# Two-layer network with four parallel sequence mixers, adaptive normalisation and gated FFN

A Trainium2 kernel in Tile, and a series of changes to it. Each change is traced through the code, then its result is given.

The kernel keeps the sixteen 128-row tiles of `x` resident in SBUF and runs two layers over them, each a mixer and a gated FFN that add back into the stream through `add_to_stream`. Weights arrive in the order of `weight_items` on the SP queue, are split by `_split` into a high and a low float32r part, and `product` adds three matmuls per weight block into a PSUM bank. `ada` computes the modulation columns in `self.mod` on VectorE, a number of items at a time between the projections, and `norm` combines them with the factor that `rstd` derives from the squares gathered by `square`. Scratch tiles come from pools with a fixed number of slots per tag, and the framework's dependency tracking places the waits between engines.

## The inputs

The reference program's inputs, by name, type and shape:

~~~text
x: float32 [1, 256, 2048]
c: float32 [1, 2048]
w_in: float32 [2, 2048, 5392]
b_in: float32 [2, 5392]
w_out: float32 [2, 2048, 2048]
norm_mix_g: float32 [2, 2048]
norm_ffn_g: float32 [2, 2048]
ada_w: float32 [2, 2048, 12288]
ada_b: float32 [2, 12288]
lru_conv_w: float32 [2, 4, 512]
lru_conv_b: float32 [2, 512]
lru_wa: float32 [2, 2, 8, 64, 64]
lru_ba: float32 [2, 2, 512]
lru_wx: float32 [2, 2, 8, 64, 64]
lru_bx: float32 [2, 2, 512]
lru_lambda: float32 [2, 2, 512]
att_q_norm_g: float32 [2, 64]
att_k_norm_g: float32 [2, 64]
hy_conv_w: float32 [2, 3, 1536]
hy_conv_b: float32 [2, 1536]
hy_w1: float32 [2, 17, 64]
hy_b1: float32 [2, 64]
hy_w2: float32 [2, 64, 64]
hy_b2: float32 [2, 64]
hy_w3: float32 [2, 64, 2048]
hy_sin_freq: float32 [2, 64]
hy_decay: float32 [2, 2048]
hy_skip: float32 [2, 2, 512]
ml_norm_g: float32 [2, 512]
ffn_w1: float32 [2, 2048, 5632]
ffn_w3: float32 [2, 2048, 5632]
ffn_w2: float32 [2, 5632, 2048]
final_g: float32 [2048]
~~~

## The kernel

This version passes the check below. Parts that the changes do not touch are left out, as marked.

~~~python
import math
from contextlib import ExitStack
import numpy as np
import concourse.bacc as bacc
import concourse.bass as bass
import concourse.tile as tile
from concourse import mybir
from concourse.bass_utils import run_bass_kernel_spmd
F32 = mybir.dt.float32
F32R = mybir.dt.float32r
AF = mybir.ActivationFunctionType
ALU = mybir.AluOpType
AX = mybir.AxisListType
PSUM = bass.MemoryType.PSUM
P = 128
DEPTH = 2
D = 2048
T = 256
KT = D // P
DFF = 5632
FB = DFF // P
EPS = 1e-6
PARTS = ((0, 15), (15, 30), (30, 44))
BIG = 1e30
_W = dict(b_in=43, nmix=16, nffn=16, ada_b=96, lcw=16, lcb=4, lba=8, lbx=8, lam=8, qg=1, kg=1,
          hcw=36, hcb=12, skip=8, mlg=4, hb1=1, hb2=1, hsf=1, fin=16)
COL = {}
_o = 0
for _n, _k in _W.items():
    COL[_n] = _o
    _o += _k
NPAR = _o
_A_X, _A_G, _B_Q, _B_K, _B_V, _C_U, _D_Q, _D_K, _D_V, _D_O, _GATES = (
    0, 512, 1024, 1536, 1664, 1792, 3328, 3840, 4352, 4864, 5376)
def _in_columns():
    c = np.arange(P)
    blocks = []
    for half in range(2):
        for part in range(3):
            for i in range(2):
                blocks.append(_C_U + part * 512 + (half * 2 + i) * P + c)
    for base in (_D_Q, _D_K, _D_V):
        blocks += [base + i * P + c for i in range(4)]
    for i in range(4):
        blocks.append(np.concatenate([_B_Q + 64 * i + np.arange(64), _B_Q + 64 * (i + 4) + np.arange(64)]))
    blocks += [_B_K + c, _B_V + c]
    blocks += [_A_X + i * P + c for i in range(4)]
    blocks += [_D_O + i * P + c for i in range(4)]
    blocks += [_A_G + i * P + c for i in range(4)]
    return np.stack(blocks)
IN_BLOCKS = _in_columns()
GATE_ROWS = np.concatenate([np.arange(4), 32 + np.arange(4), 64 + np.arange(4), 96 + np.arange(4)])
GATE_COLS = np.concatenate([_GATES + np.arange(4), _GATES + 8 + np.arange(4),
                            _GATES + 4 + np.arange(4), _GATES + 12 + np.arange(4)])
def _out_rows():
    r = [1024 + np.arange(1024)]
    for i in range(4):
        r += [512 + 64 * i + np.arange(64), 512 + 64 * (i + 4) + np.arange(64)]
    return np.concatenate(r + [np.arange(512)])
OUT_ROWS = _out_rows()
def _constants():
    f = np.float32
    c = {}
    c["ident"] = np.eye(P, dtype=f)
    misc = np.zeros((P, 16), f)
    misc[:, 0] = 1.0
    misc[:64, 1] = 1.0
    misc[64:, 2] = 1.0
    misc[1:, 3] = 1.0
    pos = np.arange(T, dtype=f)
    t = pos / f(T - 1)
    misc[:, 4] = -t[:P]
    misc[:, 5] = -t[P:]
    misc[:, 6:8] = -0.5
    misc[1:, 8] = -1.0
    misc[:, 9] = -1.0
    c["misc"] = misc
    s = np.arange(P)
    mask = np.zeros((P, 512), f)
    mask[:, :128] = np.where(s[:, None] <= s[None, :], 0, -BIG)
    mask[:, 384:] = np.where(s[:, None] >= s[None, :], 0, -BIG)
    c["mask"] = mask
    inv = (10000.0 ** (-np.arange(0, 32, 2, dtype=f) / f(32))).astype(f)
    row = np.repeat(np.arange(T // 64, dtype=f), 64)
    col = np.tile(np.arange(64, dtype=f), T // 64)
    rope = np.zeros((P, 512), f)
    perm = np.zeros((P, P), f)
    for p in range(P):
        d = p % 64
        ang = (row if d < 32 else col) * inv[d % 16]
        rope[p, :T] = np.cos(ang)
        rope[p, T:] = np.sin(ang)
        if d % 32 < 16:
            perm[p + 16, p] = -1.0
        else:
            perm[p - 16, p] = 1.0
    c["rope"] = rope
# ... lines 98 to 133 left out
def _layout(i):
    a = {k: np.asarray(v) for k, v in i.items()}
    o = {}
    o["xT"] = a["x"][0].T.reshape(KT, P, T).transpose(1, 0, 2)
    o["c"] = a["c"]
    win = a["w_in"]
    sel = win[:, :, IN_BLOCKS.reshape(-1)].reshape(DEPTH, KT, P, 21, 256)
    o["w_in"] = sel.transpose(0, 3, 2, 1, 4)
    gate = np.zeros((DEPTH, D, P), win.dtype)
    gate[:, :, GATE_ROWS] = win[:, :, GATE_COLS]
    o["w_gate"] = gate.reshape(DEPTH, KT, P, P).transpose(0, 2, 1, 3)
    o["w_out"] = a["w_out"][:, OUT_ROWS].reshape(DEPTH, KT, P, 8, 256).transpose(0, 3, 2, 1, 4)
    w13 = np.stack([a["ffn_w1"], a["ffn_w3"]], axis=2).reshape(DEPTH, KT, P, 2, FB, P)
    o["w13"] = w13.transpose(0, 4, 2, 1, 3, 5).reshape(DEPTH, FB, P, KT, 256)
    o["w2"] = a["ffn_w2"].reshape(DEPTH, FB, P, 8, 256).transpose(0, 3, 2, 1, 4)
    o["ada"] = a["ada_w"].transpose(0, 2, 1).reshape(DEPTH, 96, P, D)
    def cols(v):
        return v.reshape(-1, P).T
    par = np.zeros((P, DEPTH, NPAR), np.float32)
    for l in range(DEPTH):
        def put(name, v):
            par[:v.shape[0], l, COL[name]:COL[name] + v.shape[1]] = v
# ... lines 156 to 160 left out
        put("nffn", cols(a["norm_ffn_g"][l]))
        put("ada_b", cols(a["ada_b"][l]))
        put("lcw", cols(a["lru_conv_w"][l]))
        put("lcb", cols(a["lru_conv_b"][l]))
# ... lines 165 to 167 left out
        put("qg", np.tile(a["att_q_norm_g"][l], 2)[:, None])
        put("kg", np.tile(a["att_k_norm_g"][l], 2)[:, None])
# ... lines 170 to 178 left out
    lg = np.zeros((DEPTH, P, 2, 2, 4, P), np.float32)
    for k, name in enumerate(("lru_wa", "lru_wx")):
        w = a[name]
        for b in range(8):
# ... lines 183 to 192 left out
LEAD = 3
class Net:
    NRAW, NHL, NADA = 5, 3, 2
    BUFS = dict(h=16, y=16, p=8, s=11, e=5)
    TAGS = dict(h="h", hw="h", dec="h", w3="h", pl="h",
# ... lines 198 to 202 left out
    def __init__(self, ctx, tc, d):
# ... lines 204 to 207 left out
        self.cp = e(tc.tile_pool(name="cp", bufs=1))
        self.wp = e(tc.tile_pool(name="wp", bufs=self.NHL))
        self.sp = e(tc.tile_pool(name="sp", bufs=1))
        self.tp = e(tc.tile_pool(name="tp", bufs=5))
        self.yp = e(tc.tile_pool(name="yp", bufs=12))
        self.pa = e(tc.tile_pool(name="pa", bufs=3, space=PSUM))
        self.pm = e(tc.tile_pool(name="pm", bufs=5, space=PSUM))
        nc = self.nc
        self.par = self.cp.tile([P, DEPTH, NPAR], F32, name="par")
        nc.sync.dma_start(self.par, d["par"])
        self.ident = self.cp.tile([P, P], F32, name="ident")
        nc.sync.dma_start(self.ident, d["k_ident"])
        self.misc = self.cp.tile([P, 16], F32, name="misc")
        nc.sync.dma_start(self.misc, d["k_misc"])
        self.one = self.misc[:, 0:1]
    def nm(self, s):
        self.n += 1
        return f"{s}_{self.n}"
    def slot(self, s, dt=F32):
        tag = self.TAGS[s]
        return self.sp.tile([P, 512], dt, tag=tag, name=self.nm(s), bufs=self.BUFS[tag])
    def tmp(self, s, tag="tmp"):
        return self.tp.tile([P, T], F32, tag=tag, name=self.nm(s))
    def mtmp(self, s):
        return self.tmp(s, "mtmp")
    def tiny(self, n, s="v", tag="tiny"):
        t = self.yp.tile([P, 20], F32, tag=tag, name=self.nm(s))
        return t[:, :n]
    def bank(self, s="m"):
        return self.pm.tile([P, 512], F32, tag="m", name=self.nm(s))
    def pc(self, l, name, i=0, n=1):
        c = COL[name] + i
        return self.par[:, l, c:c + n]
    def load(self, dst, src):
        if self.last is None:
            self.nc.sync.dma_start(dst, src)
        else:
            with self.tc.issue_after(self.last):
                self.nc.sync.dma_start(dst, src)
    def weights(self, items):
        self.items = items
        self.n_dma = self.n_split = self.n_use = 0
        self.raw, self.hl = {}, {}
    def _load(self):
        ap, n = self.items[self.n_dma]
        t = self.wp.tile([P, 1024], F32, tag="raw", name=self.nm("raw"), bufs=self.NRAW)
        self.last = self.nc.sync.dma_start(t[:, :n], ap).ins
        self.raw[self.n_dma] = t
        self.n_dma += 1
    def _split(self):
        k = self.n_split
        n = self.items[k][1]
        t = self.raw.pop(k)
        hi = self.wp.tile([P, 1024], F32R, tag="hi", name=self.nm("hi"))
        lo = self.wp.tile([P, 1024], F32R, tag="lo", name=self.nm("lo"))
        self.nc.scalar.activation(hi[:, :n], t[:, :n], AF.Copy)
        self.nc.vector.tensor_tensor(lo[:, :n], t[:, :n], hi[:, :n].bitcast(F32), ALU.subtract)
        self.hl[k] = (hi, lo)
        self.n_split += 1
    def next_weights(self):
        k = self.n_use
        while self.n_dma < min(len(self.items), k + self.NRAW):
            self._load()
        while self.n_split < min(len(self.items), k + self.NHL):
            self._split()
        self.n_use += 1
        return self.hl.pop(k)
    def abank(self):
        return self.pa.tile([P, 512], F32, tag="a", name=self.nm("a"))
    def product(self, banks, acts, m):
        mm = self.nc.tensor.matmul
        nk = len(acts)
        per = 8 // m
        for done in range(0, nk, per):
            for ps in banks:
                hi, lo = self.next_weights()
                for i in range(min(per, nk - done)):
                    a = acts[done + i]
                    for b in range(m):
                        o = ps[:, b * T:(b + 1) * T]
                        c = slice((i * m + b) * P, (i * m + b + 1) * P)
                        first = done + i == 0
                        last = done + i == nk - 1
                        mm(o, hi[:, c], a[:, :T], start=first and b == 0, stop=False, skip_group_check=True)
                        mm(o, hi[:, c], a[:, T:], start=False, stop=False, skip_group_check=True)
                        mm(o, lo[:, c], a[:, :T], start=False, stop=last, skip_group_check=True)
    def products(self, n, lead, acts):
        banks = [self.abank() for _ in range(lead)]
        self.product(banks, acts, 2)
        yield from banks
        for _ in range(n - lead):
            ps = self.abank()
            self.product([ps], acts, 2)
            yield ps
    def split(self, dst, src):
        self.nc.scalar.activation(dst[:, :T], src, AF.Copy)
        self.nc.vector.tensor_tensor(dst[:, T:], src, dst[:, :T].bitcast(F32), ALU.subtract)
    def ada_init(self, order):
        nc = self.nc
        self.cb = self.cp.tile([P, D], F32, name="cb")
        nc.sync.dma_start(self.cb, self.d["c"].to_broadcast([P, D]))
        nc.scalar.activation(self.cb, self.cb, AF.Silu)
        self.mod = [self.cp.tile([P, 96], F32, name=f"mod{l}") for l in range(DEPTH)]
        self.acc = [self.cp.tile([P, 96, 2], F32, name=f"acc{l}") for l in range(DEPTH)]
        self.ada_items = [(l, b, h) for l, b in order for h in range(2)]
        self.ada_at = 0
        self.ada_left = 0.0
    def ada(self, n):
        nc = self.nc
        self.ada_left += n
        while self.ada_left >= 0.999 and self.ada_at < len(self.ada_items):
            self.ada_left -= 1
            l, b, h = self.ada_items[self.ada_at]
            self.ada_at += 1
            t = self.wp.tile([P, 1024], F32, tag="ada", name=self.nm("ada"), bufs=self.NADA)
            self.load(t, self.d["ada"][l, b, :, h * 1024:(h + 1) * 1024])
            nc.vector.scalar_tensor_tensor(t, t, 1.0, self.cb[:, h * 1024:(h + 1) * 1024], ALU.mult, ALU.mult,
                                           accum_out=self.acc[l][:, b, h:h + 1])
            if h == 1:
                nc.vector.scalar_tensor_tensor(self.mod[l][:, b:b + 1], self.acc[l][:, b, 0:1],
                                               self.acc[l][:, b, 1:2], self.pc(l, "ada_b", b), ALU.add, ALU.add)
    def modc(self, l, j, k=0, n=1):
        return self.mod[l][:, j * 16 + k:j * 16 + k + n]
    def rsqrt(self, v, n):
        nc = self.nc
        r, a = self.tiny(n, "r"), self.tiny(n, "a")
        nc.scalar.activation(a, v, AF.Sqrt)
        nc.vector.reciprocal(r, a)
        b, c = self.tiny(n, "b"), self.tiny(n, "c")
        nc.vector.tensor_tensor(b, r, r, ALU.mult)
        nc.vector.scalar_tensor_tensor(b, b, -0.5, v, ALU.mult, ALU.mult)
        nc.vector.scalar_tensor_tensor(c, b, 1.5, r, ALU.add, ALU.mult)
        return c
    def square(self, k):
        nc = self.nc
        if k == 0:
            self.sq = self.cp.tile([P, T], F32, tag="sq", name=self.nm("sq"))
            nc.scalar.activation(self.sq, self.x[0], AF.Square)
            return
        t = self.tmp("sq")
        nc.scalar.activation(t, self.x[k], AF.Square)
        nc.gpsimd.tensor_tensor(self.sq, self.sq, t, ALU.add)
    def rstd(self):
        nc = self.nc
        ps = self.bank("ss")
        for tt in range(2):
            nc.tensor.matmul(ps[:, tt:tt + 1], self.sq[:, tt * P:(tt + 1) * P], self.one, start=True, stop=True)
        v, r = self.tiny(2), self.tiny(2)
        nc.vector.tensor_scalar(v, ps[:, :2], 1.0 / D, EPS, ALU.mult, ALU.add)
        nc.gpsimd.tensor_tensor(r, v, self.misc[:, 6:8], ALU.pow)
        pb = self.bank("rb")
        for tt in range(2):
            nc.tensor.transpose(pb[:, tt * P:(tt + 1) * P], r[:, tt:tt + 1].to_broadcast([P, P]), self.ident)
        return pb[:, :T]
    def norm(self, l, gname, jsh, jsc):
        nc = self.nc
        rb = self.rstd()
        out = []
        for k in range(KT):
            g = self.tiny(1, "g", "tinyn")
            nc.vector.scalar_tensor_tensor(g, self.modc(l, jsc, k), 1.0, self.pc(l, gname, k), ALU.add, ALU.mult)
            t = self.tmp("h")
            nc.vector.scalar_tensor_tensor(t, self.x[k], g, rb, ALU.mult, ALU.mult)
            h = self.slot("h", F32R)
            sh = self.modc(l, jsh, k)
            nc.scalar.activation(h[:, :T], t, AF.Identity, bias=sh)
            nc.vector.scalar_tensor_tensor(h[:, T:], t, sh, h[:, :T].bitcast(F32), ALU.add, ALU.subtract)
            out.append(h)
        return out
    def dft(self):
        k = []
        for i in range(5):
            t = self.slot("dft")
            self.load(t, self.d["k_dft"][:, i])
            k.append(t)
        return k
    def sine(self, ps, b, sf):
        nc = self.nc
        z, n = self.mtmp("z"), self.mtmp("n")
        hi = float(np.float32(2 * math.pi))
        lo = float(2 * math.pi - np.float64(np.float32(2 * math.pi)))
        magic = 1.5 * 2.0 ** 23
        q = slice(0, 64)
        nc.vector.tensor_scalar(z[q], ps, b[q], sf[q], ALU.add, ALU.mult)
        nc.vector.tensor_scalar(n[q], z[q], 1.0 / (2 * math.pi), magic, ALU.mult, ALU.add)
        nc.vector.tensor_scalar(n[q], n[q], magic, None, ALU.subtract)
        nc.vector.scalar_tensor_tensor(z[q], n[q], -hi, z[q], ALU.mult, ALU.add)
        nc.vector.scalar_tensor_tensor(z[q], n[q], -lo, z[q], ALU.mult, ALU.add)
        nc.vector.tensor_scalar(z[q], z[q], 3.1415925, -3.1415925, ALU.min, ALU.max)
        h = self.mtmp("sin")
        nc.scalar.activation(h[q], z[q], AF.Sin)
        return h
    def spectra(self):
# ... lines 401 to 404 left out
        for l in range(DEPTH):
            w.append(self.slot("hw"))
            nc.sync.dma_start(w[l][:17, 0:64], d["hy_w1"][l])
            nc.sync.dma_start(w[l][:64, 64:128], d["hy_w2"][l])
        for l in range(DEPTH):
            dc.append(self.slot("dec"))
            nc.sync.dma_start(dc[l][:4, :], d["hy_decay"][l].rearrange("(q c) -> q c", q=4))
            nc.scalar.activation(dc[l][:4, :], dc[l][:4, :], AF.Abs)
# ... lines 413 to 417 left out
        for c, n, b in ((0, 17, "hb1"), (64, 64, "hb2")):
            for l in range(DEPTH):
                ps = self.bank()
                nc.tensor.matmul(ps[:64, :T], w[l][:n, c:c + 64], h[l], start=True, stop=True)
                h[l] = self.sine(ps[:64, :T], self.pc(l, b), self.pc(l, "hsf"))[:64, :]
        self.kept = nc.dram_tensor("spectra", (DEPTH, 2, 2, 3, P, 512), F32, kind="Internal").ap()
        self.rs = [[None, None] for _ in range(DEPTH)]
# ... lines 425 to 428 left out
    def spectrum(self, l, o, dft, h2, w3, dc):
        nc = self.nc
        hs = {}
        sq = self.slot("hsq")
        for dr in range(2):
            q = o * 2 + dr
            dec = self.bank()
            nc.tensor.matmul(dec, self.ident[:4, q:q + 1].to_broadcast([4, P]), dc[:4, :], start=True, stop=True)
            yield
            for tt in range(2):
                ps = self.bank()
                nc.tensor.matmul(ps, h2[:, tt * P:(tt + 1) * P], w3[l, q][:64, :], start=True, stop=True)
                e = self.slot("he")
                nc.scalar.activation(e, dec, AF.Exp, scale=self.misc[:, 4 + tt:5 + tt])
                nc.vector.tensor_tensor(e, ps, e, ALU.mult)
                hs[dr, tt] = e
                if dr == 0 and tt == 0:
                    nc.scalar.activation(sq, e, AF.Square)
                else:
                    s = self.slot("hs")
                    nc.scalar.activation(s, e, AF.Square)
                    nc.gpsimd.tensor_tensor(sq, sq, s, ALU.add)
                yield
        pl, mi = {}, {}
# ... lines 453 to 459 left out
        def tf(cols, src, tiles):
            ps = self.bank()
            for tt in range(2):
                nc.tensor.matmul(ps, cols(tt), src[tt], start=tt == 0, stop=tt == 1)
            for k, c in tiles:
                t = sl[k].rearrange("p h (c t) -> p h c t", c=2)[:, :, c]
                nc.scalar.activation(t, ps.rearrange("p (h t) -> p h t", h=2), AF.Copy)
        sl = [self.wp.tile([P, 2, 512], F32, tag=("hi", "lo")[(o + k) % 2], name=self.nm("spec")) for k in range(3)]
# ... lines 468 to 479 left out
        for ci in range(4):
            nc.tensor.matmul(ps[:, ci:ci + 1], sq[:, ci * P:(ci + 1) * P], self.one, start=True, stop=True)
        v = self.tiny(4)
        nc.vector.tensor_scalar(v, ps[:, :4], EPS, None, ALU.add)
        self.rs[l][o] = self.rsqrt(v, 4)
        yield
    def spectra_of(self, l, hf):
        s = []
        for o in range(2):
            s.append([self.slot("spec") for _ in range(3)])
            for k in range(3):
                self.load(s[o][k], self.kept[l, hf, o, k])
        return s
    def taps(self, src, dst, w, b, left):
        nc = self.nc
        nc.scalar.activation(dst, src, AF.Identity, bias=b, scale=w[left])
        for j, wj in enumerate(w):
            s = left - j
            if s > 0:
                nc.vector.scalar_tensor_tensor(dst[:, s:], src[:, :T - s], wj, dst[:, s:], ALU.mult, ALU.add)
            elif s < 0:
                nc.vector.scalar_tensor_tensor(dst[:, :s], src[:, -s:], wj, dst[:, :s], ALU.mult, ALU.add)
    def hyena(self, l, hf, pv, dft, spec, rs):
        nc = self.nc
        z = []
        for part in range(3):
            dst = self.slot("hz")
            for ci in range(2):
                ch = part * 4 + hf * 2 + ci
                self.taps(pv[part][:, ci * T:(ci + 1) * T], dst[:, ci * T:(ci + 1) * T],
                          [self.pc(l, "hcw", j * 12 + ch) for j in range(3)], self.pc(l, "hcb", ch), 1)
            z.append(dst)
        cur = z[0]
        for o in range(2):
            pt = self.bank()
            for tt in range(2):
                for ci in range(2):
                    nc.tensor.transpose(pt[:, tt * T + ci * P:tt * T + (ci + 1) * P],
                                        cur[:, ci * T + tt * P:ci * T + (tt + 1) * P], self.ident)
            vt = self.slot("vt")
            nc.scalar.activation(vt, pt, AF.Copy)
            ys = []
            for i in range(2):
                pu = self.bank()
                for c, base in ((0, 0), (1, 2)):
                    for tt in range(2):
                        nc.tensor.matmul(pu[:, c * T:(c + 1) * T], dft[tt][:, (base + i) * P:(base + i + 1) * P],
                                         vt[:, tt * T:(tt + 1) * T], start=tt == 0, stop=tt == 1)
                ta, tb = self.slot("ta"), self.slot("tb")
                s0 = spec[o][0 if i == 0 else 2]
                nc.vector.tensor_tensor(ta, pu, s0, ALU.mult)
                if i == 0:
                    nc.vector.tensor_tensor(tb, pu, spec[o][1], ALU.mult)
                else:
                    v3 = lambda t: t.rearrange("p (a b) -> p a b", a=2)
                    nc.vector.tensor_tensor(v3(tb), v3(pu), v3(s0)[:, ::-1, :], ALU.mult)
                nc.gpsimd.tensor_tensor(ta[:, :T], ta[:, :T], ta[:, T:], ALU.subtract)
                nc.gpsimd.tensor_tensor(tb[:, :T], tb[:, :T], tb[:, T:], ALU.add)
                ys.append((ta, tb))
            py = self.bank()
            nxt = self.slot("hn")
            for ci in range(2):
                o_ = py[:, ci * T:(ci + 1) * T]
                for i in range(2):
                    for c in range(2):
                        nc.tensor.matmul(o_, ys[i][c][:, ci * P:(ci + 1) * P],
                                         dft[3 + i][:, c * T:(c + 1) * T], start=(i, c) == (0, 0), stop=(i, c) == (1, 1))
                n_ = nxt[:, ci * T:(ci + 1) * T]
                nc.scalar.activation(n_, cur[:, ci * T:(ci + 1) * T], AF.Copy, scale=self.pc(l, "skip", o * 4 + hf * 2 + ci))
                k = hf * 2 + ci
                nc.vector.scalar_tensor_tensor(n_, o_, rs[o][:, k:k + 1], n_, ALU.mult, ALU.add)
# ... lines 551 to 639 left out
    def mlstm(self, l, pq, pk, pv, gates):
# ... lines 641 to 686 left out
        for hp in range(2):
# ... lines 688 to 713 left out
            for tt in range(2):
# ... lines 715 to 735 left out
                for j in range(2):
# ... lines 737 to 741 left out
                    k = tt * 4 + hp * 2 + j
                    nc.scalar.activation(s[:, :P], o, AF.Square, accum_out=ss[:, k:k + 1])
        v = self.tiny(8)
        nc.vector.tensor_scalar(v, ss, 1.0 / P, EPS, ALU.mult, ALU.add)
        r = self.rsqrt(v, 8)
        out = []
        for hp in range(2):
            pb = self.bank()
            for tt in range(2):
                for j in range(2):
                    o = ht[tt, hp][:, j * P:(j + 1) * P]
                    k = tt * 4 + hp * 2 + j
                    nc.vector.tensor_scalar(o, o, r[:, k:k + 1], None, ALU.mult)
                    nc.tensor.transpose(pb[:, j * T + tt * P:j * T + (tt + 1) * P], o, self.ident)
            hn = self.slot("hd")
            for j in range(2):
                nc.scalar.activation(hn[:, j * T:(j + 1) * T], pb[:, j * T:(j + 1) * T], AF.Copy,
                                     scale=self.pc(l, "mlg", hp * 2 + j))
            out.append(hn)
        return out
    def softplus(self):
        nc = self.nc
        lam = self.cp.tile([P, DEPTH, 8], F32, name="lam")
        x, z, z2, s = (self.cp.tile([P, DEPTH, 8], F32, name=n) for n in ("sx", "sz", "sz2", "ss"))
        for l in range(DEPTH):
            nc.vector.tensor_copy(lam[:, l], self.pc(l, "lam", 0, 8))
        nc.scalar.activation(x, lam, AF.Abs)
        nc.scalar.activation(x, x, AF.Exp, scale=-1.0)
        nc.vector.tensor_scalar(z, x, 2.0, None, ALU.add)
        nc.vector.reciprocal(z, z)
        nc.vector.tensor_tensor(z, z, x, ALU.mult)
        nc.vector.tensor_tensor(z2, z, z, ALU.mult)
        nc.vector.tensor_scalar(s, z2, 2.0 / 17, 2.0 / 15, ALU.mult, ALU.add)
        for k in range(13, 0, -2):
            nc.vector.tensor_tensor(s, s, z2, ALU.mult)
            nc.vector.tensor_scalar(s, s, 2.0 / k, None, ALU.add)
        nc.vector.tensor_tensor(s, s, z, ALU.mult)
        nc.vector.tensor_scalar(lam, lam, -1.0, 0.0, ALU.mult, ALU.max)
        nc.vector.tensor_tensor(s, s, lam, ALU.add)
        self.sp4 = self.cp.tile([P, DEPTH, 8], F32, name="sp4")
        self.sp8 = self.cp.tile([P, DEPTH, 8], F32, name="sp8")
        nc.vector.tensor_scalar(self.sp4, s, 4.0, None, ALU.mult)
        nc.vector.tensor_scalar(self.sp8, s, -8.0, None, ALU.mult)
    def rglru(self, l, px):
        nc = self.nc
        wg = [self.slot("lw") for _ in range(4)]
        for i in range(4):
            self.load(wg[i], self.d["lru_w"][l, :, i * 512:(i + 1) * 512])
        xc = []
        for i in range(2):
            t = self.slot("xc")
            for j in range(2):
                k = i * 2 + j
                self.taps(px[i][:, j * T:(j + 1) * T], t[:, j * T:(j + 1) * T],
                          [self.pc(l, "lcw", q * 4 + k) for q in range(4)], self.pc(l, "lcb", k), 2)
            xc.append(t)
        it = [(dr, i, j) for dr in range(2) for i in range(2) for j in range(2)]
        r, gi, th = ({(dr, i): self.slot(n) for dr in range(2) for i in range(2)} for n in ("lr", "li", "lt"))
        def cut(j):
            return slice(j * T, (j + 1) * T)
        for dr in range(2):
            for i in range(2):
                for g, t, bn in ((0, r, "lba"), (1, gi, "lbx")):
                    ps = self.bank()
                    for j in range(2):
                        k = i * 2 + j
                        nc.tensor.matmul(ps[:, cut(j)], wg[g * 2 + dr][:, k * P:(k + 1) * P], xc[i][:, cut(j)],
                                         start=True, stop=True)
                        nc.scalar.activation(t[dr, i][:, cut(j)], ps[:, cut(j)], AF.Sigmoid,
                                             bias=self.pc(l, bn, dr * 4 + k))
        for dr, i, j in it:
            k = dr * 4 + i * 2 + j
# ... lines 814 to 818 left out
        for dr in range(2):
            for i in range(2):
                a, s, u = r[dr, i], th[dr, i], gi[dr, i]
                nc.scalar.activation(s, s, AF.Sqrt)
                nc.vector.scalar_tensor_tensor(u, a, 1.0, u, ALU.add, ALU.mult)
                nc.gpsimd.tensor_tensor(s, s, xc[i], ALU.mult)
                nc.vector.tensor_tensor(u, u, s, ALU.mult)
                e = 0 if dr == 0 else T - 1
                nc.vector.memset(a.rearrange("p (a b) -> p a b", a=2)[:, :, e:e + 1], 0.0)
                if dr == 0:
                    hs[i] = self.slot("lh")
                    nc.vector.tensor_tensor_scan(hs[i], a, u, 0.0, ALU.mult, ALU.add)
                else:
                    hb = self.slot("lb")
                    nc.vector.tensor_tensor_scan(hb[:, ::-1], a[:, ::-1], u[:, ::-1], 0.0, ALU.mult, ALU.add)
                    nc.vector.tensor_tensor(hs[i], hs[i], hb, ALU.add)
        return hs
    def gated(self, h, g, s):
        out = []
        for i in range(2):
            self.nc.vector.tensor_tensor(h[i], h[i], g[i], ALU.mult)
            for j in range(2):
                y = self.slot(s, F32R)
                self.split(y, h[i][:, j * T:(j + 1) * T])
                out.append(y)
        return out
    def proj(self, l, h, blk, func=AF.Identity, scale=False):
        nc = self.nc
        ps = next(self.banks)
        o = self.slot("p")
        for b in range(2):
            c = slice(b * T, (b + 1) * T)
            if scale:
                nc.scalar.activation(o[:, c], ps[:, c], func, bias=self.bqs[:, l, blk - 12 + b:blk - 11 + b],
                                     scale=P ** -0.5)
            else:
                nc.scalar.activation(o[:, c], ps[:, c], func, bias=self.pc(l, "b_in", blk + b))
        self.ada(self.rate)
        return o
    def mixer(self, l, h):
# ... lines 859 to 862 left out
        for hf in range(2):
            spec = self.spectra_of(l, hf)
            pv = [self.proj(l, h, hf * 6 + i * 2) for i in range(3)]
            yc += self.hyena(l, hf, pv, dft, spec, self.rs[l])
        dq = [self.proj(l, h, 12 + i * 2, scale=True) for i in range(2)]
        dk = [self.proj(l, h, 16 + i * 2) for i in range(2)]
        dv = [self.proj(l, h, 20 + i * 2) for i in range(2)]
        ps = self.abank()
        self.product([ps], h, 1)
        gates = self.mtmp("gates")
        nc.scalar.activation(gates, ps[:, :T], AF.Identity, bias=self.pc(l, "b_in", 42))
        hd = self.mlstm(l, dq, dk, dv, gates)
        pq = [self.proj(l, h, 24), self.proj(l, h, 26)]
# ... lines 876 to 884 left out
    def add_to_stream(self, l, acts, jg, squares, lead):
        for j, ps in enumerate(self.products(8, lead, acts)):
            for b in range(2):
                k = j * 2 + b
                self.nc.vector.scalar_tensor_tensor(self.x[k], ps[:, b * T:(b + 1) * T], self.modc(l, jg, k),
                                                    self.x[k], ALU.mult, ALU.add)
                if squares:
                    self.square(k)
            self.ada(self.rate)
    def ffn(self, l, h):
        nc = self.nc
        for p, (k0, k1) in enumerate(PARTS):
            gs = []
            for ps in self.products(k1 - k0, 1 if p else LEAD, h):
                s = self.tmp("s")
                nc.scalar.activation(s, ps[:, :T], AF.Silu)
                nc.vector.tensor_tensor(s, s, ps[:, T:], ALU.mult)
                g = self.slot("g", F32R)
                self.split(g, s)
                gs.append(g)
                self.ada(32 / 14 if p == 0 else self.rate)
            self.add_to_stream(l, gs, 5, p == len(PARTS) - 1, 1)
    def weight_items(self):
        d, it = self.d, []
        def put(aps, k0, k1, w=256):
            per = 1024 // w
            for k in range(k0, k1, per):
                n = min(per, k1 - k)
                it.extend((ap[:, k:k + n, :].rearrange("p a b -> p (a b)"), n * w) for ap in aps)
        def pairs(aps, lead, k0=0, k1=KT):
            put(aps[:lead], k0, k1)
            for ap in aps[lead:]:
                put([ap], k0, k1)
        for l in range(DEPTH):
            w = [d["w_in"][l, j] for j in range(21)]
            pairs(w[:12], LEAD)
            put([d["w_gate"][l]], 0, KT, P)
            pairs(w[12:], 1)
            pairs([d["w_out"][l, j] for j in range(8)], LEAD)
            for p, (k0, k1) in enumerate(PARTS):
                pairs([d["w13"][l, j] for j in range(k0, k1)], 1 if p else LEAD)
                pairs([d["w2"][l, j] for j in range(8)], 1, k0, k1)
        return it
    def run(self, out):
        nc, d = self.nc, self.d
        self.spectra()
        xs = self.cp.tile([P, KT, T], F32, name="x")
        self.x = [xs[:, k] for k in range(KT)]
        for q in range(4):
            nc.sync.dma_start(xs[:, q * 4:q * 4 + 4], d["xT"][:, q * 4:q * 4 + 4])
        order = [(0, j * 16 + k) for k in range(16) for j in (1, 0)]
        order += [(0, j * 16 + k) for j in (2, 4, 3, 5) for k in range(16)]
        order += [(1, j * 16 + k) for j in (1, 0, 2, 4, 3, 5) for k in range(16)]
        self.ada_init(order)
        self.weights(self.weight_items())
        self.bqs = self.cp.tile([P, DEPTH, 4], F32, name="bqs")
        nc.vector.tensor_scalar(self.bqs, self.par[:, :, COL["b_in"] + 12:COL["b_in"] + 16], P ** -0.5, None, ALU.mult)
        for k in range(KT):
            self.square(k)
        self.softplus()
        self.ada(64)
        rates = ((96 / 29, 64 / 50), (96 / 29, 0.0))
        for l in range(DEPTH):
            h = self.norm(l, "nmix", 0, 1)
            self.rate = rates[l][0]
            y = self.mixer(l, h)
            self.add_to_stream(l, y, 2, True, LEAD)
            h = self.norm(l, "nffn", 3, 4)
            self.rate = rates[l][1]
            self.ffn(l, h)
        rb = self.rstd()
        for q in range(4):
            t = self.wp.tile([P, 4, T], F32, tag="raw", name=self.nm("o"), bufs=self.NRAW)
            for i in range(4):
                k = q * 4 + i
                nc.vector.scalar_tensor_tensor(t[:, i], self.x[k], self.pc(0, "fin", k), rb, ALU.mult, ALU.mult)
            nc.sync.dma_start(out[:, q * 4:q * 4 + 4], t)
def kernel(**inputs):
    arrays = _layout(inputs)
    nc = bacc.Bacc("TRN2", target_bir_lowering=False, num_devices=1)
    d = {k: nc.dram_tensor("in_" + k, v.shape, F32, kind="ExternalInput").ap() for k, v in arrays.items()}
    out = nc.dram_tensor("out_0", (P, KT, T), F32, kind="ExternalOutput").ap()
    with tile.TileContext(nc) as tc, ExitStack() as ctx:
        Net(ctx, tc, d).run(out)
    r = run_bass_kernel_spmd(nc, [{"in_" + k: v for k, v in arrays.items()}], core_ids=[0])
    return np.ascontiguousarray(r.results[0]["out_0"].transpose(2, 1, 0)).reshape(1, T, D)
~~~

## The check

Each version is built for the chip and then run in the instruction-level simulator with its race detector on. The run must end, and the outputs must be finite and agree with the reference within bounds. A version can fail by a data race (a PSUM bank conflict among them), a semaphore race, a deadlock, NaN or inf, wrong values, a read of memory that it has not written, or a refusal by the build. The simulator fills memory that was never written with NaN and refuses most reads of bytes that still belong to an earlier tile. Tile gives a tile its slot at its first write; tiles of one tag take their slots in the order in which the code first writes them, while other ready work may be reordered; a deadlock over slots is found when the kernel is built.

## Change 1, to the kernel above

~~~diff
--- before.py
+++ after.py
@@ -44,8 +44,8 @@
     for i in range(4):
         blocks.append(np.concatenate([_B_Q + 64 * i + np.arange(64), _B_Q + 64 * (i + 4) + np.arange(64)]))
     blocks += [_B_K + c, _B_V + c]
+    blocks += [_D_O + i * P + c for i in range(4)]
     blocks += [_A_X + i * P + c for i in range(4)]
-    blocks += [_D_O + i * P + c for i in range(4)]
     blocks += [_A_G + i * P + c for i in range(4)]
     return np.stack(blocks)
 IN_BLOCKS = _in_columns()
@@ -311,21 +311,35 @@
         self.acc = [self.cp.tile([P, 96, 2], F32, name=f"acc{l}") for l in range(DEPTH)]
         self.ada_items = [(l, b, h) for l, b in order for h in range(2)]
         self.ada_at = 0
+        self.part = self.cp.tile([P, 32, 2], F32, name="part")
         self.ada_left = 0.0
-    def ada(self, n):
+    def ada(self, n, wide=False):
         nc = self.nc
         self.ada_left += n
         while self.ada_left >= 0.999 and self.ada_at < len(self.ada_items):
             self.ada_left -= 1
             l, b, h = self.ada_items[self.ada_at]
             self.ada_at += 1
+            if wide and self.ada_at % 3:
+                for q in range(2):
+                    c = slice(h * 1024 + q * 512, h * 1024 + q * 512 + 512)
+                    t = self.slot("ad")
+                    self.load(t, self.d["ada"][l, b, :, c])
+                    nc.vector.scalar_tensor_tensor(t, t, 1.0, self.cb[:, c], ALU.mult, ALU.mult,
+                                                   accum_out=self.part[:, b, q:q + 1])
+                nc.vector.tensor_tensor(self.acc[l][:, b, h:h + 1], self.part[:, b, 0:1], self.part[:, b, 1:2], ALU.add)
+                if h == 1:
+                    self.ada_sum(l, b)
+                continue
             t = self.wp.tile([P, 1024], F32, tag="ada", name=self.nm("ada"), bufs=self.NADA)
             self.load(t, self.d["ada"][l, b, :, h * 1024:(h + 1) * 1024])
             nc.vector.scalar_tensor_tensor(t, t, 1.0, self.cb[:, h * 1024:(h + 1) * 1024], ALU.mult, ALU.mult,
                                            accum_out=self.acc[l][:, b, h:h + 1])
             if h == 1:
-                nc.vector.scalar_tensor_tensor(self.mod[l][:, b:b + 1], self.acc[l][:, b, 0:1],
-                                               self.acc[l][:, b, 1:2], self.pc(l, "ada_b", b), ALU.add, ALU.add)
+                self.ada_sum(l, b)
+    def ada_sum(self, l, b):
+        self.nc.vector.scalar_tensor_tensor(self.mod[l][:, b:b + 1], self.acc[l][:, b, 0:1], self.acc[l][:, b, 1:2],
+                                            self.pc(l, "ada_b", b), ALU.add, ALU.add)
     def modc(self, l, j, k=0, n=1):
         return self.mod[l][:, j * 16 + k:j * 16 + k + n]
     def rsqrt(self, v, n):
@@ -343,15 +357,21 @@
         if k == 0:
             self.sq = self.cp.tile([P, T], F32, tag="sq", name=self.nm("sq"))
             nc.scalar.activation(self.sq, self.x[0], AF.Square)
+            self.sqs = [self.sq]
             return
         t = self.tmp("sq")
         nc.scalar.activation(t, self.x[k], AF.Square)
-        nc.gpsimd.tensor_tensor(self.sq, self.sq, t, ALU.add)
+        if k < KT - 2:
+            nc.gpsimd.tensor_tensor(self.sq, self.sq, t, ALU.add)
+        else:
+            self.sqs.append(t)
     def rstd(self):
         nc = self.nc
         ps = self.bank("ss")
-        for tt in range(2):
-            nc.tensor.matmul(ps[:, tt:tt + 1], self.sq[:, tt * P:(tt + 1) * P], self.one, start=True, stop=True)
+        for n, sq in enumerate(self.sqs):
+            for tt in range(2):
+                nc.tensor.matmul(ps[:, tt:tt + 1], sq[:, tt * P:(tt + 1) * P], self.one, start=n + tt == 0, stop=n == 2,
+                                 skip_group_check=True)
         v, r = self.tiny(2), self.tiny(2)
         nc.vector.tensor_scalar(v, ps[:, :2], 1.0 / D, EPS, ALU.mult, ALU.add)
         nc.gpsimd.tensor_tensor(r, v, self.misc[:, 6:8], ALU.pow)
@@ -942,7 +962,7 @@
         for k in range(KT):
             self.square(k)
         self.softplus()
-        self.ada(64)
+        self.ada(64, wide=True)
         rates = ((96 / 29, 64 / 50), (96 / 29, 0.0))
         for l in range(DEPTH):
             h = self.norm(l, "nmix", 0, 1)
~~~

The change reorders `_D_O` before `_A_X` in `_in_columns`, sends two of every three items of the first `ada` call through `slot("ad")` and `self.part`, and has `rstd` sum three tiles of `self.sqs` in PSUM. Two things are to be checked: whether every `proj` in `mixer` reads the block its consumer expects, and whether both columns of `ps` accumulate all of `self.sqs`.

`_layout` gathers `w_in` by `IN_BLOCKS` into 21 pairs of 128-column blocks, and `weight_items` streams the pairs by index. `proj` takes its product from `next(self.banks)`, and its `blk` only selects the bias. Blocks 28 and 29 are `_B_K` and `_B_V`. In the kernel above, `_A_X` follows in blocks 30 to 33, pairs 15 and 16, and `_D_O` in blocks 34 to 37, pairs 17 and 18. The edit swaps these runs and touches neither `mixer`, `proj` nor `weight_items`. The kernel above is correct, so the calls that draw pairs 15 and 16 need `_A_X`. They now receive products of the `_D_O` columns, and the calls that draw pairs 17 and 18 receive `_A_X`.

In `rstd`, `start=n + tt == 0` holds for one of six matmuls. It clears the written-bits of the whole bank, so column 1 begins by overwriting, and the four matmuls for `n` of 1 and 2 add. `self.sqs` covers 14 + 1 + 1 squares, so both columns are complete.

The normalisation is right, but two branches of the mixer compute on each other's inputs, and `out` carries wrong values.

Verdict: it gives wrong values.

Result: the version gave wrong values.

~~~text
output 0 (1, 256, 2048): relative error 9.389e-01 (under 2e-2 is asked for); farthest at (0, 183, 1671): -5.422174453735352 for 3.577691078186035
~~~

## Change 2, to the kernel above

~~~diff
--- before.py
+++ after.py
@@ -311,21 +311,35 @@
         self.acc = [self.cp.tile([P, 96, 2], F32, name=f"acc{l}") for l in range(DEPTH)]
         self.ada_items = [(l, b, h) for l, b in order for h in range(2)]
         self.ada_at = 0
+        self.part = self.cp.tile([P, 32, 2], F32, name="part")
         self.ada_left = 0.0
-    def ada(self, n):
+    def ada(self, n, wide=False):
         nc = self.nc
         self.ada_left += n
         while self.ada_left >= 0.999 and self.ada_at < len(self.ada_items):
             self.ada_left -= 1
             l, b, h = self.ada_items[self.ada_at]
             self.ada_at += 1
+            if wide and self.ada_at % 3:
+                for q in range(2):
+                    c = slice(h * 1024 + q * 512, h * 1024 + q * 512 + 512)
+                    t = self.slot("ad")
+                    self.load(t, self.d["ada"][l, b, :, c])
+                    nc.vector.scalar_tensor_tensor(t, t, 1.0, self.cb[:, c], ALU.mult, ALU.mult,
+                                                   accum_out=self.part[:, b, q:q + 1])
+                nc.vector.tensor_tensor(self.acc[l][:, b, h:h + 1], self.part[:, b, 0:1], self.part[:, b, 1:2], ALU.add)
+                if h == 1:
+                    self.ada_sum(l, b)
+                continue
             t = self.wp.tile([P, 1024], F32, tag="ada", name=self.nm("ada"), bufs=self.NADA)
             self.load(t, self.d["ada"][l, b, :, h * 1024:(h + 1) * 1024])
             nc.vector.scalar_tensor_tensor(t, t, 1.0, self.cb[:, h * 1024:(h + 1) * 1024], ALU.mult, ALU.mult,
                                            accum_out=self.acc[l][:, b, h:h + 1])
             if h == 1:
-                nc.vector.scalar_tensor_tensor(self.mod[l][:, b:b + 1], self.acc[l][:, b, 0:1],
-                                               self.acc[l][:, b, 1:2], self.pc(l, "ada_b", b), ALU.add, ALU.add)
+                self.ada_sum(l, b)
+    def ada_sum(self, l, b):
+        self.nc.vector.scalar_tensor_tensor(self.mod[l][:, b:b + 1], self.acc[l][:, b, 0:1], self.acc[l][:, b, 1:2],
+                                            self.pc(l, "ada_b", b), ALU.add, ALU.add)
     def modc(self, l, j, k=0, n=1):
         return self.mod[l][:, j * 16 + k:j * 16 + k + n]
     def rsqrt(self, v, n):
@@ -343,15 +357,21 @@
         if k == 0:
             self.sq = self.cp.tile([P, T], F32, tag="sq", name=self.nm("sq"))
             nc.scalar.activation(self.sq, self.x[0], AF.Square)
+            self.sqs = [self.sq]
             return
         t = self.tmp("sq")
         nc.scalar.activation(t, self.x[k], AF.Square)
-        nc.gpsimd.tensor_tensor(self.sq, self.sq, t, ALU.add)
+        if k < KT - 2:
+            nc.gpsimd.tensor_tensor(self.sq, self.sq, t, ALU.add)
+        else:
+            self.sqs.append(t)
     def rstd(self):
         nc = self.nc
         ps = self.bank("ss")
-        for tt in range(2):
-            nc.tensor.matmul(ps[:, tt:tt + 1], self.sq[:, tt * P:(tt + 1) * P], self.one, start=True, stop=True)
+        for n, sq in enumerate(self.sqs):
+            for tt in range(2):
+                nc.tensor.matmul(ps[:, tt:tt + 1], sq[:, tt * P:(tt + 1) * P], self.one, start=n + tt == 0, stop=n == 2,
+                                 skip_group_check=True)
         v, r = self.tiny(2), self.tiny(2)
         nc.vector.tensor_scalar(v, ps[:, :2], 1.0 / D, EPS, ALU.mult, ALU.add)
         nc.gpsimd.tensor_tensor(r, v, self.misc[:, 6:8], ALU.pow)
@@ -942,7 +962,7 @@
         for k in range(KT):
             self.square(k)
         self.softplus()
-        self.ada(64)
+        self.ada(64, wide=True)
         rates = ((96 / 29, 64 / 50), (96 / 29, 0.0))
         for l in range(DEPTH):
             h = self.norm(l, "nmix", 0, 1)
~~~

The change sends two of every three items of the first `ada` call through half-width `slot("ad")` tiles and `self.part`, and has `rstd` sum `self.sq` and the last two squares in PSUM. Two things are to be checked: whether both columns of `ps` accumulate all three tiles under the single `start`, and whether the `slot("ad")` tiles get slots without blocking later tiles of their tag.

`square` puts tiles 0 to 13 into `self.sq` and appends the squares of tiles 14 and 15, so `self.sqs` has three entries. Those two hold two of the five `tmp` slots, and no `tmp` tile is asked for between them and `rstd`. `rstd` issues six matmuls into one bank, each over 128 partitions. The Trainium skill's page "PSUM — Partial Sum Buffer" states that a starting matmul clears the written-bits of its whole bank in the quadrants it writes, and that a later one overwrites where the bit is clear and adds where it is set. Only `n + tt == 0` starts, and it runs first, because the framework keeps accesses to one bank of a tile in code order. Column 1 then finds its bit clear and overwrites, and the four remaining matmuls add, two per column.

The first `ada` call handles 64 items, and `self.ada_at % 3` is nonzero for 43 of them, which makes 86 `slot("ad")` tiles. Each is written by `self.load` and used in place by one `scalar_tensor_tensor`, then by nothing. That instruction needs only the load, `self.cb` and `self.part`, so every slot comes back without any later tile. The index `b` runs to 31, inside the 32 rows of `self.part`.

Verdict: it passes the check.

Result: the version passed the check.

## Change 3, on top of change 2

~~~diff
--- before.py
+++ after.py
@@ -361,10 +361,7 @@
             return
         t = self.tmp("sq")
         nc.scalar.activation(t, self.x[k], AF.Square)
-        if k < KT - 2:
-            nc.gpsimd.tensor_tensor(self.sq, self.sq, t, ALU.add)
-        else:
-            self.sqs.append(t)
+        nc.gpsimd.tensor_tensor(self.sq, self.sq, t, ALU.add)
     def rstd(self):
         nc = self.nc
         ps = self.bank("ss")
~~~

The change makes `square` add every square after the first into `self.sq`, so that `self.sqs` keeps one entry, and leaves the loop in `rstd` as it is. Two things are to be checked: whether `ps` may be read correctly when no matmul of the loop has `stop` set, and whether `self.sq` holds all sixteen squares when `rstd` reads it.

With one entry in `self.sqs`, `n` is only 0, so the loop issues two matmuls and `stop=n == 2` is false for both. The Trainium skill's page "PSUM — Partial Sum Buffer" states that the last-matmul flag has no observable effect on the hardware and that a synchronised read in the middle of a group is allowed. `skip_group_check=True` turns off the group check. The matmul with `tt` of 0 starts, clears the bits of the bank and writes column 0. The second does not start, finds the bit of column 1 clear and overwrites. Nothing is left to add. The `tensor_scalar` that reads `ps[:, :2]` depends on both writes, so the framework makes it wait for them.

`square(0)` writes `self.sq` with a Square activation. Each of the calls for `k` of 1 to 15 squares into a `tmp` tile and then adds it to `self.sq` on GpSimd, in place. Every addition reads what the one before it wrote, so the fifteen form one ordered chain. The matmuls read `self.sq` after the last link, when sixteen squares are in it, as division by `D` requires.

Verdict: it passes the check.

Result: the version passed the check.

## Change 4, on top of change 2

~~~diff
--- before.py
+++ after.py
@@ -368,10 +368,8 @@
     def rstd(self):
         nc = self.nc
         ps = self.bank("ss")
-        for n, sq in enumerate(self.sqs):
-            for tt in range(2):
-                nc.tensor.matmul(ps[:, tt:tt + 1], sq[:, tt * P:(tt + 1) * P], self.one, start=n + tt == 0, stop=n == 2,
-                                 skip_group_check=True)
+        for tt in range(2):
+            nc.tensor.matmul(ps[:, tt:tt + 1], self.sq[:, tt * P:(tt + 1) * P], self.one, start=True, stop=True)
         v, r = self.tiny(2), self.tiny(2)
         nc.vector.tensor_scalar(v, ps[:, :2], 1.0 / D, EPS, ALU.mult, ALU.add)
         nc.gpsimd.tensor_tensor(r, v, self.misc[:, 6:8], ALU.pow)
@@ -962,7 +960,7 @@
         for k in range(KT):
             self.square(k)
         self.softplus()
-        self.ada(64, wide=True)
+        self.ada(64)
         rates = ((96 / 29, 64 / 50), (96 / 29, 0.0))
         for l in range(DEPTH):
             h = self.norm(l, "nmix", 0, 1)
~~~

The change makes `rstd` multiply only `self.sq` by `self.one`, one matmul per column, and drops `wide=True` from the first `ada` call, leaving `square` as it is. Two things are to be checked: whether the full-width path of `ada` fills `self.mod` for all of its items, and whether `self.sq` alone holds the sum of all sixteen squares that `rstd` divides by `D`.

The first call is now `self.ada(64)` with `wide` at its default `False`, so the half-width branch is never entered and `self.part` is never touched. The 64 items are blocks 0 to 31 of layer 0 in two halves. Each half loads 1024 columns, multiplies them with the same columns of `self.cb` and writes `self.acc[l][:, b, h:h + 1]`. At `h == 1`, `ada_sum` writes `self.mod`. The first `norm` reads columns 0 to 31, and all of them are filled.

`square` still branches on `k < KT - 2`, which is 14. Tile 0 is written to `self.sq`, tiles 1 to 13 are added to it, and tiles 14 and 15 only go to `self.sqs`. After the edit `rstd` reads `self.sq` alone, and no printed line reads `self.sqs`. The sum therefore covers 14 × 128 = 1792 features but is still multiplied by `1.0 / D` with `D` of 2048.

The mean square is too small and the power of -0.5 too large: for a row with evenly spread squares by sqrt(16/14), about 1.07. This factor enters both norms of each layer and scales `out` itself at the end.

Verdict: it gives wrong values.

Result: the version gave wrong values.

~~~text
output 0 (1, 256, 2048): relative error 1.841e-01 (under 2e-2 is asked for); farthest at (0, 3, 1671): -2.781294584274292 for -0.7569891810417175
~~~

## Change 5, on top of change 2

~~~diff
--- before.py
+++ after.py
@@ -368,10 +368,8 @@
     def rstd(self):
         nc = self.nc
         ps = self.bank("ss")
-        for n, sq in enumerate(self.sqs):
-            for tt in range(2):
-                nc.tensor.matmul(ps[:, tt:tt + 1], sq[:, tt * P:(tt + 1) * P], self.one, start=n + tt == 0, stop=n == 2,
-                                 skip_group_check=True)
+        for tt in range(2):
+            nc.tensor.matmul(ps[:, tt:tt + 1], self.sq[:, tt * P:(tt + 1) * P], self.one, start=True, stop=True)
         v, r = self.tiny(2), self.tiny(2)
         nc.vector.tensor_scalar(v, ps[:, :2], 1.0 / D, EPS, ALU.mult, ALU.add)
         nc.gpsimd.tensor_tensor(r, v, self.misc[:, 6:8], ALU.pow)
~~~

The change replaces the loop over `self.sqs` in `rstd` with one matmul per column on `self.sq`, each with `start=True` and `stop=True`, and leaves `square` as it is. Two things are to be checked: whether `self.sq` contains the squares of all sixteen tiles of `self.x`, and whether the first column of `ps` keeps its value when the second matmul starts in the same bank.

`square(0)` writes the square of `self.x[0]` into `self.sq`. For `k` from 1 to 13 the test `k < KT - 2` holds, since `KT - 2` is 14, and the square is added there on GpSimd. For `k` of 14 and 15 the `else` branch runs `self.sqs.append(t)` and leaves `self.sq` alone. The loop that read `self.sqs` is gone from `rstd`, and no other printed line reads the list. `self.sq` thus holds 14 of 16 squares, 1792 of 2048 features.

Both matmuls start in the same bank. The Trainium skill's page "PSUM — Partial Sum Buffer" states that a start clears the written-bits of the bank but not its data. Column 0 keeps its sum, no later matmul adds to it, and `tensor_scalar` reads both columns intact. The bank is not at fault.

That `tensor_scalar` multiplies by `1.0 / D` with the full 2048, so the mean square lacks tiles 14 and 15. With evenly spread squares the factor comes out sqrt(16/14), about 1.07, too large. Both norms of each layer use it, and the final `rstd` scales `out` by it directly.

Verdict: it gives wrong values.

Result: the version gave wrong values.

~~~text
output 0 (1, 256, 2048): relative error 1.841e-01 (under 2e-2 is asked for); farthest at (0, 3, 1671): -2.7812893390655518 for -0.7569609880447388
~~~
